# A change to a kernel

A Trainium2 kernel in Tile for eight cores. Each change is traced through the code before it is run; then its result is given, and at the end why.

## The inputs

From the reference program:

~~~python
D_MODEL = 1024
BATCH = 1
SEQ = 1024
DEPTH = 2
GRID_W = 64
CTX_LEN = 256
HEAD_DIM = 64
NA_HEADS = 6
NA_WIN_ROWS = 8
NA_WIN_COLS = 16
GQA_HEADS = 6
GQA_KV_HEADS = 2
Q_BLOCK = 128
ROPE_THETA = 10000.0
HG_HEADS = 4
HG_CHUNK = 64
LB_FLOOR = 1e-30
WA = NA_HEADS * HEAD_DIM
WB = GQA_HEADS * HEAD_DIM
WKV = GQA_KV_HEADS * HEAD_DIM
WC = HG_HEADS * HEAD_DIM
MIX_WIDTH = WA + WB + WC
COL_LAYOUT = (('a_k', WA), ('a_v', WA), ('b_k', WKV), ('b_v', WKV), ('c_f', WC), ('c_b', WC), ('c_i', WC),
              ('a_q', WA), ('b_q', WB), ('c_q', WC), ('c_g', WC))
KEY_SIDE_COLS = 2 * WA + 2 * WKV + 3 * WC
IN_COLS = KEY_SIDE_COLS + WA + WB + 2 * WC
D_FF = 2816
CONV_W = 3
N_MOD = 6
DEEPNORM_ALPHA = (2.0 * DEPTH) ** 0.25
DEEPNORM_BETA = (8.0 * DEPTH) ** -0.25
LN_EPS = 1e-6
RMS_EPS = 1e-6
kernel_name = 'hybrid_natten_gqa_hgrn2_dit_block'
_drawn_inputs = setup_float32
def setup_float32(seed: int = 0) -> dict:
    key = jax.random.key(0)
    ks = jax.random.split(key, 21)
    def nrm(k, shape, scale):
        return jax.random.normal(k, shape, jnp.float32) * scale
    D = D_MODEL
    return {
        'x': nrm(ks[0], (BATCH, SEQ, D), 1.0),
        'c': nrm(ks[1], (BATCH, D), 1.0),
        'ctx': nrm(ks[2], (BATCH, CTX_LEN, D), 1.0),
        'c_ctx': nrm(ks[3], (D,), 1.0),
        'w_ada': nrm(ks[4], (DEPTH, D, N_MOD * D), 0.5 * D ** -0.5),
        'b_ada': nrm(ks[5], (DEPTH, N_MOD * D), 0.02),
        'w_in': nrm(ks[6], (DEPTH, D, IN_COLS), D ** -0.5),
        'w_out': nrm(ks[7], (DEPTH, MIX_WIDTH, D), DEEPNORM_BETA * MIX_WIDTH ** -0.5),
        'na_rpb': nrm(ks[8], (DEPTH, NA_HEADS, 2 * NA_WIN_ROWS - 1, 2 * NA_WIN_COLS - 1), 0.1),
        'q_norm': 1.0 + nrm(ks[9], (DEPTH, HEAD_DIM), 0.02),
        'k_norm': 1.0 + nrm(ks[10], (DEPTH, HEAD_DIM), 0.02),
        'hg_lower_bound': 1.0 + nrm(ks[11], (DEPTH, 2, WC), 0.1),
        'hg_norm': 1.0 + nrm(ks[12], (DEPTH, HEAD_DIM), 0.02),
        'ln1_g': 1.0 + nrm(ks[13], (DEPTH, D), 0.02),
        'ln1_b': nrm(ks[14], (DEPTH, D), 0.02),
        'w_up': nrm(ks[15], (DEPTH, D, 2 * D_FF), D ** -0.5),
        'conv_w': nrm(ks[16], (DEPTH, CONV_W, 2 * D_FF), CONV_W ** -0.5),
        'conv_b': nrm(ks[17], (DEPTH, 2 * D_FF), 0.02),
        'w_down': nrm(ks[18], (DEPTH, D_FF, D), DEEPNORM_BETA * D_FF ** -0.5),
        'ln2_g': 1.0 + nrm(ks[19], (DEPTH, D), 0.02),
        'ln2_b': nrm(ks[20], (DEPTH, D), 0.02),
    }
def setup_float32(seed=0):
    import zlib
    import numpy as np
    out = dict(_drawn_inputs(seed))
    spreads = {}
    factors = {'ctx': 6.899,
     'c_ctx': 3.063,
     'b_ada': 5.545,
     'na_rpb': 64.0,
     'q_norm': 23.527,
     'k_norm': 21.982,
     'hg_lower_bound': 8.0,
     'hg_norm': 51.434,
     'conv_b': 8.0}
    for name, (base, spread) in spreads.items():
        noise = np.random.default_rng([zlib.crc32(name.encode()), seed]).standard_normal(out[name].shape)
        drawn = base * np.exp(spread * noise) if base else spread * noise
        out[name] = jnp.asarray(drawn.astype(out[name].dtype))
    for name, factor in factors.items():
        out[name] = (out[name] * factor).astype(out[name].dtype)
    return out
def setup_inputs():
    return {k: jnp.asarray(v).astype(jnp.bfloat16) for k, v in setup_float32(0).items()}
~~~

## The kernel

This version passes the check below. Parts that the changes do not touch are left out, as marked.

~~~python
from contextlib import ExitStack
import ml_dtypes
import numpy as np
import concourse.bass as bass
from concourse import mybir
F32 = mybir.dt.float32
BF = mybir.dt.bfloat16
I32 = mybir.dt.int32
AF = mybir.ActivationFunctionType
ALU = mybir.AluOpType
AX = mybir.AxisListType
GROUPS = [list(range(8))]
ALPHA = float((2.0 * 2) ** 0.25)
NEG = -1e30
ALLAX = ("core_a", "core_b", "hbm")
def input_shard_spec():
    return {
        "x": (None, ALLAX, None),
        "ctx": (None, ALLAX, None),
        "w_ada": (None, None, ALLAX),
        "b_ada": (None, ALLAX),
    }
def _constants():
    bf = ml_dtypes.bfloat16
    p = np.arange(128)
    ident = np.eye(128)
    ones = np.ones((128, 128))
    bd64 = (p[:, None] // 64 == p[None, :] // 64) / 64.0
# ... lines 29 to 38 left out
    sh, th = (s // 16) % 2, (t // 16) % 2
    m1 = [blk & (sh == 0) & (th == 1), blk & (sh == 1) & (th == 0)]
    half = s // 16 == t // 16
    m2 = [half & (s <= t), half & (s >= t)]
    cb = np.concatenate([ident, ones, bd64, m1[0], m1[1], m2[0], m2[1]], axis=1)
    g4 = (p[:, None] % 32 == p[None, :] % 32) / 1024.0
    rst = np.ones((128, 640))
    rst[:, ::32] = 0
    flip = np.zeros((128, 128))
    flip[p, 64 * (p // 64) + 63 - p % 64] = 1
    selh = np.zeros((128, 5, 4))
    selh[0, 0, 0] = selh[127, 0, 1] = 1
    for j in range(4):
        selh[32 * j, 1 + j, 2] = selh[32 * j + 31, 1 + j, 3] = 1
    cb = np.concatenate([cb, rst, flip, selh.reshape(128, 20)], axis=1)
# ... lines 54 to 114 left out
def kernel(tc, ins, outs, dbg=None):
# ... lines 116 to 118 left out
    cp = es.enter_context(tc.tile_pool(name="const", bufs=1))
    ring = es.enter_context(tc.tile_pool(name="ring", bufs=5))
    wk = es.enter_context(tc.tile_pool(name="work", bufs=1))
    pp = es.enter_context(tc.tile_pool(name="psum", bufs=1, space=bass.MemoryType.PSUM))
    dp = es.enter_context(tc.tile_pool(name="dram", bufs=1, space=bass.MemoryType.DRAM))
    V, S, G, T = nc.vector, nc.scalar, nc.gpsimd, nc.tensor
    def pA(dt=F32, w=1024):
        return pp.tile([128, w], dt, name="pA", tag="pA", bufs=2)
    def pB(dt=F32, w=512):
        return pp.tile([128, w], dt, name="pB", tag="pB", bufs=4)
    SHARE = {"aT": "GK", "GWw": "GW", "fg0": "GW", "fg1": "G2", "G2w": "G2", "bmw": "bm", "PPw": "PP", "ms": "cq", "tmc": "tcx", "Y": "rl", "rl": "rl", "fin": "ta", "hs": "tb", "hg": "attl", "x1l": "xl", "x2l": "xl",
             "xin": "xl", "cin": "xc", "x1c": "xc", "x2c": "xc", "rc": "tcx", "xn": "rl", "kht": "kht", "hmod": "hmod", "rr_t1": "rd",
             "cg": "osq2", "ors": "osq2", "rr_sq": "osq2", "rr_rs": "ta", "rr_qn": "tb", "h2": "hT", "bq": "G2", "convr": "khc",
             "misc": "xnc", "PC": "PB", "khat": "qx1", "cva": "g", "Pc": "g", "junk": "kk", "junkv": "qx1",  "PTc": "g", "ln1_g": "lng", "ln2_g": "lng", "XT": "ta",
             "ln1_b": "lnb", "ln2_b": "lnb", "ln1_gc": "lngc", "ln2_gc": "lngc", "ln1_bc": "lnbc", "ln2_bc": "lnbc",
             "misb": "attl", "qc": "khc"}
    BUFS = {"rl": 2, "P": 3, "PT": 3, "xl": 2, "xc": 2, "g": 5, "rd": 2, "osq2": 2, "PB": 2, "hT": 1, "sums": 3}
    def W(shape, dt, tag, bufs=1):
        tg = SHARE.get(tag, tag)
        return wk.tile(shape, dt, name=tag, tag=tg, bufs=BUFS.get(tg, bufs))
    def mm(o, lhsT, rhs, start=True, stop=True, **kw):
        return T.matmul(o, lhsT, rhs, start=start, stop=stop, skip_group_check=True, **kw)
# ... lines 141 to 148 left out
    def act_tables(n=6):
        return S.add_instruction(mybir.InstLoadActFuncSet(
            name=nc.get_next_instruction_name(), act_func_set_id=n, engine=mybir.EngineType.Activation, ins=[], outs=[]))
    def order(later, earlier):
        tc.add_manual_dep(raw(later), raw(earlier).name,
                          mybir.DependencyInfo(mybir.DependencyClass.NoSync, mybir.DependencyReason.SCHED_ONLY))
    def follow(later, earlier):
        tc.add_manual_dep(raw(later), raw(earlier).name,
                          mybir.DependencyInfo(mybir.DependencyClass.Sync, mybir.DependencyReason.DATA))
    warm_ps = [None]
    def warm(after, n=2):
        for j in range(n):
            x = mm(warm_ps[0][:, 0:512], ident, rst[:, 0:512])
            if j == 0:
                follow(x, after)
    def raw(i):
        return getattr(i, "inst", getattr(i, "ins", i))
# ... lines 166 to 169 left out
    cbi = cp.tile([128, 384], BF, name="cbi")
# ... lines 171 to 176 left out
    cf = cp.tile([128, cf_np.shape[1]], F32, name="cf")
    S.dma_start(cf[:], cfd[:])
    ident, ones, bd64 = (cbi[:, i * 128:(i + 1) * 128] for i in range(3))
    g4, identf, rotf = (cf[:, i * 128:(i + 1) * 128] for i in range(3))
    def rtile(nm):
        return ring.tile([128, 4096], BF, name=nm, tag="ring")
    sent = []
    hold = []
    def wload(o, i):
        x = nc.sync.dma_start(o, i)
        if len(sent) >= 3:
            follow(x, sent[-3])
        for h in hold:
            follow(x, h)
        sent.append(x)
    def load_wada(l):
        src = ins["w_ada"][l].rearrange("(k p) n -> p k n", p=128)
        w0 = rtile("wada0").rearrange("p (k n) -> p k n", k=8)
        w1 = rtile("wada1").rearrange("p (k n) -> p k n", k=8)
        for q in range(2):
            k = slice(4 * q, 4 * q + 4)
            wload(w0[:, k, :], src[:, k, 0:512])
        wload(w1[:, :, 0:256], src[:, :, 512:768])
        w = (w0, w1)
        b = w1[0:1, 0:3, 256:512]
        nc.sync.dma_start(b, ins["b_ada"][l:l + 1, :].rearrange("o (k n) -> o k n", n=256))
        return w, b
    def load_win(l, until=None):
        src = ins["w_in"][l].rearrange("(k p) n -> p k n", p=128)
        ts = [None] * 6
        for n, c in enumerate((0, 1, 2, 3, 4, 5)):
            if n == 1 and until is not None:
                hold[:] = [until]
            t = (rtile("win") if n < 5 else W([128, 4096], BF, "PPw")).rearrange("p (k n) -> p k n", k=8)
            for q in range(2):
                wload(t[:, 4 * q:4 * q + 4, :], src[:, 4 * q:4 * q + 4, 512 * c:512 * c + 512])
            ts[c] = t
        hold.clear()
        return ts
    def load_wout(l):
        src = ins["w_out"][l]
        t0 = rtile("wo0").rearrange("p (k n) -> p k n", k=4)
        t1 = rtile("wo1").rearrange("p (k n) -> p k n", k=4)
        for q in range(4):
            wload((t0, t1)[q // 2][:, 2 * (q % 2):2 * (q % 2) + 2, :], src[256 * q:256 * q + 256, :].rearrange("(k p) n -> p k n", p=128))
        return [t0[:, k, :] for k in range(4)] + [t1[:, k, :] for k in range(4)]
    def load_wup(l, slots):
        src = ins["w_up"][l].rearrange("(k p) n -> p k n", p=128)
        ts = []
        for c in range(11):
            t = (rtile("wup") if slots.get(c) is None else slots[c]).rearrange("p (k v n) -> p k v n", k=8, v=2)
            for v in range(2):
                wload(t[:, :, v, :], src[:, :, 2816 * v + 256 * c:2816 * v + 256 * c + 256])
            ts.append(t)
        return ts
    def load_wdn(l):
        src = ins["w_down"][l].rearrange("(k p) n -> p k n", p=128)
        res = []
        for c in range(6):
            n = 4 if c < 5 else 2
            t = rtile("wdn").rearrange("p (k n) -> p k n", k=4)
            for q in range(0, n, 2):
                wload(t[:, q:q + 2, :], src[:, 4 * c + q:4 * c + q + 2, :])
            res += [t[:, k, :] for k in range(n)]
        return res
    wada = load_wada(0)
    epsc = cp.tile([128, 2], F32, name="epsc")
    V.memset(epsc[:, 0:1], 1e-6)
    V.memset(epsc[:, 1:2], 1.0)
    eps, one = epsc[:, 0:1], epsc[:, 1:2]
    AQZ = cp.tile([128, 6, 160], BF, name="AQZ")
    BQZ = cp.tile([128, 2, 3, 160], BF, name="BQZ")
    kvk = cp.tile([128, 640], BF, name="kvk")
    kvv = cp.tile([128, 768], BF, name="kvv")
    cv = cp.tile([32, 768], BF, name="cv")
    qx0 = cp.tile([128, 4, 160], BF, name="qx0")
    kx0 = cp.tile([128, 4, 160], BF, name="kx0")
    Pbd = cp.tile([128, 3, 4, 128], BF, name="Pbd")
    Sbd = cp.tile([128, 2, 4, 128], BF, name="Sbd")
    attc = cp.tile([128, 2, 4, 32], BF, name="attc")
    vic = cp.tile([128, 256], BF, name="vic")
    V.memset(kvv[:], 1.0)
    V.memset(cv[:], 1.0)
    for t_ in (AQZ, BQZ, qx0, kx0, Pbd, Sbd, attc, vic):
        V.memset(t_[:], 0.0)
    pm = pB(BF, 1024)
    T.transpose(pm[:, 0:16], misc[0:16, :], ident[0:16, 0:16])
    sm = cp.tile([128, 48], F32, name="sm")
    sT = cp.tile([128, 8, 2], BF, name="sT")
# ... lines 266 to 273 left out
    def modulation_parts(l, wada, res):
        w, b = wada
        ms = W([2, 768], BF, "ms")
# ... lines 277 to 296 left out
        def pick(r, n):
            return ident[0:16, r:r + 1].broadcast_to([16, n])
        def gate(gi, after):
            r0, r1 = ((2, 3), (6, 7))[gi]
            g = W([128, 1024], BF, "gate%d" % gi)
            for q, (r_, c0, w_) in enumerate(((r0, 512, 256), (r1, 0, 256), (r1, 256, 512))):
                if q != 1:
                    pg = pB()
                mm(pg[:, 256 * (q % 2):256 * (q % 2) + w_], pick(2 * r_, 128), mg[:, c0:c0 + w_])
                if q:
                    order(S.copy(g[:, 512 * (q - 1):512 * q], pg[:]), after)
            gc = None
            if l == 0:
                pgc = pB()
                for j in range(4):
                    c0 = (512, 0, 256, 512)[j]
                    rr = r0 if j == 0 else r1
                    mm(pgc[32 * j:32 * j + 32, 0:256], pick(2 * rr + 1, 32), mg[:, c0:c0 + 256], tile_position=(0, 32 * j))
                gc = W([128, 256], BF, "gatec%d" % gi)
                S.copy(gc[:], pgc[:, 0:256])
            return g, gc
        def col(m, k, v, plus1=False):
            return (mT1 if plus1 else mT)[:, v, 8 * m + k:8 * m + k + 1]
        def cols(m, v, plus1=False):
            return (mT1 if plus1 else mT)[:, v, 8 * m:8 * m + 8]
        col.all = cols
        res.extend((col, gate))
    def modulation(l, wada):
        res = []
        for _ in modulation_parts(l, wada, res):
            pass
        return res
    def rowsum():
        return W([128, 2, 4], F32, "sums", 3)
    def rstd(nvar, after=None, scale=1.0):
        rs = W([128, 1], F32, "rs", 4)
        i_ = S.activation(rs[:], nvar, AF.Ln, bias=eps, scale=-scale)
        if after is not None:
            order(i_, after)
        S.activation(rs[:], rs[:], AF.Exp, scale=-0.5)
        return rs
    def square(x, acc, scale=1.0):
        junk = W([128, 768], BF, "junk")
        S.activation(junk[:, 0:x.shape[1]], x, AF.Square, scale=scale, accum_out=acc)
    def square_v(x, acc, scale):
        junk = W([128, 256], BF, "junkv")
        V.scalar_tensor_tensor(junk[:, 0:x.shape[1]], x, scale, x, ALU.mult, ALU.mult, accum_out=acc)
    def stats(s, n, after=None):
        t = W([128, 2], F32, "mq", 2)
        V.tensor_reduce(t[:], s[:, :, 0:n], AX.X, ALU.add)
        nv = W([128, 1], F32, "nv", 2)
        V.scalar_tensor_tensor(nv[:], t[:, 0:1], t[:, 0:1], t[:, 1:2], ALU.mult, ALU.subtract)
        V.tensor_scalar(nv[:], nv[:], 0.0, None, ALU.min)
        rs = rstd(nv[:], after, 2.0 ** -20)
        mv = W([128, 1], F32, "mv", 2)
        V.tensor_scalar(mv[:], t[:, 0:1], 1.0 / 1024, None, ALU.mult)
        return mv, rs
    def sums_ctx(s):
        pe = pB()
        mm(pe[:, 0:2], g4, s[:, :, 0])
        return pe
    def stats_ctx(pe, after=None):
        mv = W([128, 2], F32, "mvc", 2)
        e2 = W([128, 2], F32, "e2", 2)
        V.tensor_copy(e2[:], pe[:, 0:2])
        V.scalar_tensor_tensor(mv[:, 1:2], e2[:, 0:1], e2[:, 0:1], e2[:, 1:2], ALU.mult, ALU.subtract)
        V.tensor_scalar(mv[:, 1:2], mv[:, 1:2], 0.0, None, ALU.min)
        return e2, rstd(mv[:, 1:2], after)
    def input_stats(xl, xc):
        st = W([128, 2, 6], F32, "st")
        mv = W([128, 2], F32, "mvx")
        for q in range(2):
            V.bn_stats(st[:, q, :], xl[:, 512 * q:512 * q + 512])
        V.bn_aggr(mv[:], st[:].rearrange("p a b -> p (a b)"))
        rs = rstd(mv[:, 1:2], None, -1.0)
        V.bn_stats(st[:, 0, :], xc)
        mc = W([128, 2], F32, "mcx")
        V.bn_aggr(mc[:], st[:, 0, :])
        sc = rowsum()
        V.tensor_scalar(sc[:, 0, 0:1], mc[:, 0:1], 256.0, None, ALU.mult)
        V.scalar_tensor_tensor(mc[:, 1:2], mc[:, 0:1], mc[:, 0:1], mc[:, 1:2], ALU.mult, ALU.add)
        V.tensor_scalar(sc[:, 1, 0:1], mc[:, 1:2], 256.0, None, ALU.mult)
        return (mv, rs), sums_ctx(sc)
    last_mod = [None]
    def ln_modulate_T(xl, xc, col, m_shift, m_scale, dst, lat0, ctx0, dt, st=None, halo=False):
        if xc is not None:
            mvc, rsc = stats_ctx(st[1])
# ... lines 384 to 393 left out
        nb = W([128, 1], F32, "nb")
# ... lines 395 to 406 left out
        if halo:
# ... lines 408 to 416 left out
            with tc.collective(replica_groups=GROUPS, shared_outs=[hg[:]], sems=1) as cc:
                (s0,) = cc.sems
                cc.remote_dma_broadcast_einops(hg[:], hs[:], remote_sem=s0, repeat="R v f -> S (R v) f")
                cc.wait_inc(s0, 16, acquire=[hg[:]])
        for k in range(8):
            T.transpose(pts[k // 4][:, 128 * (k % 4):128 * (k % 4) + 128], xn[:, 128 * k:128 * k + 128], idn)
# ... lines 423 to 444 left out
        return halo_in
    def residual_ln(xl, xc, yl, yc, lng, lnb, outl, outc, gate, more=True, after=None):
        rl = W([128, 1024], F32, "rl")
        s = rowsum()
# ... lines 449 to 490 left out
    def norm_vectors():
        pm = pB(BF, 1024)
        T.transpose(pm[:, 0:14], misb[0:14, :], ident[0:14, 0:14])
        mt = cp.tile([128, 14], F32, name="mt")
        V.tensor_copy(mt[:], pm[:, 0:14])
        qg = cp.tile([128, 2], F32, name="qg")
        V.tensor_scalar(qg[:], mt[:, 0:2], 0.125, None, ALU.mult)
        kg = mt[:, 2:4]
        hgg = mt[:, 4:6]
        lbt = cp.tile([128, 20], F32, name="lbt")
# ... lines 501 to 507 left out
        V.tensor_scalar(lbt[:, 12:16], lbt[:, 12:16], 1e-30, None, ALU.max)
        V.tensor_tensor(lbt[:, 16:20], lbt[:, 4:8], lbt[:, 12:16], ALU.add)
        ln1mlb, lbm, lbc = lbt[:, 8:12], lbt[:, 12:16], lbt[:, 16:20]
        return kg, qg, hgg, ln1mlb, lbm, lbc
    xl, xc = xt[:], ct[:]
    mod_next = modulation(0, wada)
    cb = cp.tile([128, cb_np.shape[1] - 384], BF, name="cb")
    M1 = cb[:, 0:256].rearrange("p (d t) -> p d t", d=2)
    M2 = cb[:, 256:512].rearrange("p (d t) -> p d t", d=2)
    rst = cb[:, 512:1152]
    flip = cb[:, 1152:1280]
    selh = cb[:, 1280:1300].rearrange("p (j c) -> p j c", j=5)
    pcb = cp.tile([128, 648], BF, name="pcb")
    G.dma_start(pcb[:], pcbd[bass.ds(pid, 1), :, :].rearrange("o p n -> (o p) n"))
    pcf = cp.tile([128, 320], F32, name="pcf")
    G.dma_start(pcf[:], pcfd[bass.ds(pid, 1), :, :].rearrange("o p n -> (o p) n"))
    idx = cp.tile([1, 2], I32, name="idx")
    G.dma_start(idx[:], idxd[bass.ds(pid, 1), :])
    misb = W([14, 128], BF, "misb")
    row = 0
    for nm in ("q_norm", "k_norm", "hg_norm"):
        for hh in range(2):
# ... lines 530 to 533 left out
    cosT, sinT = pcf[:, 0:160], pcf[:, 160:320]
    G.dma_start(cb[:], cbd[:, 384:])
    wmt = cp.tile([17, 48], F32, name="wmt")
# ... lines 537 to 539 left out
    PAD = 160
    rpbp = dp.tile([1, 2 * PAD + 5580], BF, name="rpbp")
# ... lines 542 to 547 left out
        bm = W([128, 6, 640], BF, "bm")
# ... lines 549 to 567 left out
    def load_ln(l, which):
        r = []
        for nm in ("ln%d_g" % which, "ln%d_b" % which):
            t = W([128, 1024], BF, nm)
            G.dma_start(t[:], ins[nm][l].partition_broadcast(128))
            c = None
            if l == 0:
                c = W([128, 256], BF, nm + "c")
                for j in range(4):
                    G.dma_start(c[32 * j:32 * j + 32, :], ins[nm][l, 256 * j:256 * j + 256].partition_broadcast(32))
            r.append((t, c))
        return r
    win = load_win(0, got_mod[0])
    st_in = input_stats(xl, xc)
    for l in range(2):
        full = l == 0
        col, gate = mod_next
        hT = W([128, 8, 160], BF, "hT")
        ln_modulate_T(xl, xc, col, 0, 1, hT, 0, 128, F32, st_in)
        if l == 0:
            kg, qg, hgg, ln1mlb, lbm, lbc = norm_vectors()
        bm = load_bias(l)
# ... lines 590 to 592 left out
        def wblk(c0):
            t = win[c0 // 512]
            return lambda k: t[:, k, c0 % 512:c0 % 512 + 128]
        def proj(ps, wsel, n=160):
            for k in range(8):
                mm(ps, wsel(k), hT[:, k, 0:n], start=(k == 0), stop=(k == 7))
        pk = pB()
# ... lines 600 to 602 left out
        def rms_rope(ps, nb, gain, emit):
            n = nb * 160
            sq = W([128, 480], BF, "rr_sq")
            S.activation(sq[:, 0:n], ps, AF.Square)
            p2 = pB()
            mm(p2[:, 0:n], bd64, sq[:, 0:n])
            rsd = W([128, 480], F32, "rr_rs")
            S.activation(rsd[:, 0:n], p2[:, 0:n], AF.Ln, bias=eps)
            S.activation(rsd[:, 0:n], rsd[:, 0:n], AF.Exp, scale=-0.5)
            qn = W([128, 480], F32, "rr_qn")
            V.scalar_tensor_tensor(qn[:, 0:n], ps, gain, rsd[:, 0:n], ALU.mult, ALU.mult)
            p3 = pB()
            q3 = qn[:, 0:n].rearrange("p (b t) -> p b t", t=160)
            mm(p3[:, 0:n], rotf, qn[:, 0:n])
            t1 = W([128, 480], F32, "rr_t1")
            t1v = t1[:, 0:n].rearrange("p (b t) -> p b t", t=160)
            V.tensor_tensor(t1v, p3[:, 0:n].rearrange("p (b t) -> p b t", t=160),
                            sinT.unsqueeze(1).broadcast_to([128, nb, 160]), ALU.mult)
            V.tensor_tensor(q3, q3, cosT.unsqueeze(1).broadcast_to([128, nb, 160]), ALU.mult)
            emit(q3, t1v)
        pk = pB()
        proj(pk[:, 0:160], wblk(768))
        def emit_k(qnv, t1v):
            V.tensor_tensor(kvk[:, 480:640], qnv[:, 0, :], t1v[:, 0, :], ALU.add)
        rms_rope(pk[:, 0:160], 1, kg[:, l:l + 1], emit_k)
        pv = pB()
        for lo, hi, o in ((384, 512, 0), (512, 768, 128), (896, 1024, 384)):
            for k in range(8):
                mm(pv[:, o:o + hi - lo], hT[:, k, 0:128], win[lo // 512][:, k, lo % 512:lo % 512 + hi - lo],
                   start=(k == 0), stop=(k == 7))
        S.copy(kvv[:].rearrange("p (g h f) -> p g h f", g=4, h=3)[:, :, 0::2, :], pv[:].rearrange("p (g h f) -> p g h f", g=4, h=2))
        pv = pB()
        for lo, hi, o in ((384, 512, 0), (512, 768, 128), (896, 1024, 384)):
            for k in range(8):
                mm(pv[0:32, o:o + hi - lo], hT[:, k, 128:160], win[lo // 512][:, k, lo % 512:lo % 512 + hi - lo],
                   start=(k == 0), stop=(k == 7))
        kv_done = S.copy(cv[:].rearrange("p (g h f) -> p g h f", g=4, h=3)[:, :, 0::2, :], pv[0:32, :].rearrange("p (g h f) -> p g h f", g=4, h=2))
        GK = W([128, 8, 640], BF, "GK")
        GW = W([128, 8, 768], BF, "GW")
        GV = W([128, 2, 768], BF, "GV")
        with tc.collective(replica_groups=GROUPS, shared_outs=[GK[:], GW[:], GV[:]], sems=3) as cc:
            s0, s1, s2 = cc.sems
            cc.remote_dma_broadcast_einops(GK[:], kvk[:], remote_sem=s0, repeat="R p f -> S p R f")
            cc.remote_dma_broadcast_einops(GW[:], kvv[:], remote_sem=s1, repeat="R p f -> S p R f")
            cc.remote_dma_broadcast_einops(GV[:], cv[:].rearrange_multi_partition("(p e) f -> p e f", p=16),
                                           remote_sem=s2, repeat="R p e f -> S (R p) e f")
            cc.wait_inc(s0, 16, acquire=[GK[:]])
            cc.wait_inc(s1, 16, acquire=[GW[:]])
            cc.wait_inc(s2, 16, acquire=[GV[:]])
        if l == 0:
            pc = pB(BF, 1024)
            for i in range(4):
                T.transpose(pc[:, 88 * i:88 * i + 88], convr[:, i, :], ident[0:88, 0:88])
            cvt = cp.tile([128, 352], F32, name="cvt")
            V.tensor_copy(cvt[:], pc[:, 0:352])
            base = nc.tensor.value_load(idx[0:1, 0:1], min_val=0, max_val=3)
        g1, g2 = gate(0, kv_done), gate(1, kv_done)
        zc = W([128, 2, 320], F32, "g")
        for d in range(2):
            pz = pB()
# ... lines 663 to 684 left out
        def blk(a):
            return a.rearrange("p (b s) -> p b s", s=32)
# ... lines 687 to 697 left out
        V.tensor_tensor(khat[:].rearrange("p a t -> p (a t)"), t0[:], kk[:], ALU.mult)
        pv = pB()
        for k in range(8):
            mm(pv[:, 0:256], hT[:, k, 0:128], win[3][:, k, 0:256], start=(k == 0), stop=(k == 7))
        for k in range(8):
            mm(pv[0:32, 256:512], hT[:, k, 128:160], win[3][:, k, 0:256], start=(k == 0), stop=(k == 7))
        vi = W([128, 256], BF, "vi")
        S.copy(vi[:], pv[:, 0:256])
        S.copy(vic[0:32, :], pv[0:32, 256:512])
        nq = 160 if full else 128
        pq = pB()
        for b in range(3):
            proj(pq[:, 160 * b:160 * b + nq], wblk_any(win, 1792 + 128 * b), n=nq)
        pq3 = pq[:, 0:480].rearrange("p (b t) -> p b t", t=160)
        for hh in range(2):
            r = slice(64 * hh, 64 * hh + 64)
            S.mul(AQZ[r, hh::2, 0:nq], pq3[r, :, 0:nq], 0.125)
        pq = pB()
        for g in range(3):
            proj(pq[:, 160 * g:160 * g + 160], wblk_any(win, 2176 + 128 * g), n=160)
        def emit_q(qnv, t1v):
            for h in range(6):
                v, g = h // 3, h % 3
                d, r = slice(64 * v, 64 * v + 64), slice(64 * (h % 2), 64 * (h % 2) + 64)
                V.tensor_tensor(BQZ[d, v, g, 0:nq], qnv[r, h // 2, 0:nq], t1v[r, h // 2, 0:nq], ALU.add)
        rms_rope(pq[:, 0:480], 3, qg[:, l:l + 1], emit_q)
        pcq = pB()
        for t in range(2):
            proj(pcq[:, 160 * t:160 * t + 160], wblk(2560 + 128 * t))
        cq = W([128, 320], F32, "cq")
        S.mul(cq[:], pcq[:, 0:320], 0.125)
        pcg = pB()
        for t in range(2):
            proj(pcg[:, 160 * t:160 * t + 160], wblk(2816 + 128 * t))
        cg = W([128, 320], F32, "cg")
        sg = W([128, 320], F32, "sg")
        V.tensor_copy(cg[:], pcg[:, 0:320])
        if full:
            wada = load_wada(1)
        wout = load_wout(l)
        MX = W([128, 8, 160], BF, "MX")
        KC = W([128, 4, 2, 128], BF, "KC")
        for e in range(2):
            S.copy(KC[:, :, e, :].rearrange("p b (r t) -> p b r t", r=8),
                   GK[:].rearrange("p r (b t) -> p b r t", b=4)[:, :, :, 128 + e:160:2])
        def kwin(t, b):
            return GK[:, bass.ds(base + t, 1), 160 * b:160 * b + 128].rearrange("p o t -> p (o t)")
        def vwin(t, c):
            return GW[:, bass.ds(base + t, 1), c:128 + c].rearrange("p o t -> p (o t)")
        def kctx(b):
            return KC[:, b, :, :].rearrange("p e t -> p (e t)")
        PP = W([128, 5120], BF, "PP")
        Ps = [PP[:, 1280 * i:1280 * i + 1280] for i in range(2)]
        PTs = [PP[:, 2560 + 1280 * i:3840 + 1280 * i].rearrange("p (t q) -> p t q", t=10) for i in range(2)]
        def extra():
# ... lines 753 to 764 left out
            for j in range(5):
                pu = pB()
                for i in range(4):
                    tl = i % 2
                    if j < 4:
                        r0 = 32 * j
                        mm(pu[:, 128 * i:128 * i + 128], kht[r0:r0 + 32, 128 * i:128 * i + 128],
                           vi[r0:r0 + 32, 128 * tl:128 * tl + 128], tile_position=(r0, 0))
                    else:
                        mm(pu[:, 128 * i:128 * i + 128], khc[:, 128 * i:128 * i + 128],
                           vic[0:32, 128 * tl:128 * tl + 128], tile_position=(0, 0))
                for hh in range(2):
                    r = slice(64 * hh, 64 * hh + 64)
                    dst = Uc[r, j, :, :] if j < 4 else gs[r, 256:512].rearrange("p (i v) -> p i v", i=4)
                    S.copy(dst, pu[r, :].rearrange("p (i v) -> p i v", i=4)[:, :, r])
                if j % 2:
# ... lines 781 to 807 left out
            with tc.collective(replica_groups=GROUPS, shared_outs=[G2[:]], sems=1) as cc:
                (s0,) = cc.sems
                cc.remote_dma_broadcast_einops(G2[:], gs[:], remote_sem=s0, repeat="R p f -> S p R f")
                cc.wait_inc(s0, 16, acquire=[G2[:]])
            cqb = cq[:].unsqueeze(1).broadcast_to([128, 2, 320])
            def two(a):
                return a.rearrange("p (d n) -> p d n", d=2)
            t1 = W([128, 640], F32, "g")
            S.activation(t1[:], bb[:], AF.Exp)
            D = W([128, 640], F32, "g")
# ... lines 818 to 856 left out
            if full:
# ... lines 858 to 864 left out
                P = W([128, 768], BF, "Pc")
# ... lines 866 to 871 left out
                PT = W([128, 6, 128], BF, "PTc")
# ... lines 873 to 884 left out
                for hh in range(2):
# ... lines 886 to 891 left out
                    for g in range(3):
                        h = 3 * hh + g
                        V.tensor_tensor(MX[64 * (h % 2):64 * (h % 2) + 64, 3 + h // 2, 128:160], pob[r, hh, g, :], rdc[r, 3 + g], ALU.mult)
                yield
            attl = W([128, 2, 4, 128], BF, "attl")
            for hh in range(2):
                r = slice(64 * hh, 64 * hh + 64)
                ta = W([128, 512], F32, "ta")
                tb = W([128, 512], F32, "tb")
                for lev, tt_, M in ((0, ta, M1), (1, tb, M2)):
                    qx, kx = lv[lev]
                    ps = pB()
                    for i in range(4):
                        mm(ps[:, 128 * i:128 * i + 128], kx[r, i, 0:128], qx[r, i, 0:128], tile_position=(64 * hh, 0))
                    for d in range(2):
                        V.tensor_tensor(tt_[:, 256 * d:256 * d + 256].rearrange("p (i t) -> p i t", i=2),
                                        ps[:, 256 * d:256 * d + 256].rearrange("p (i t) -> p i t", i=2),
                                        M[:, d:d + 1, :].broadcast_to([128, 2, 128]), ALU.mult)
                    yield
                G.tensor_tensor(attl[:, hh, :, :].rearrange("p i t -> p (i t)"), ta[:], tb[:], ALU.add)
                if full:
                    ps = pB()
                    for lev in range(2):
                        qx, kx = lv[lev]
                        for i in range(4):
                            mm(ps[0:32, 128 * lev + 32 * i:128 * lev + 32 * i + 32], kx[r, i, 128:160], qx[r, i, 128:160],
                               tile_position=(64 * hh, 0))
                    tc_ = W([32, 2, 128], F32, "tcx")
                    for lev, M in ((0, M1), (1, M2)):
                        for d in range(2):
                            V.tensor_tensor(tc_[:, lev, 64 * d:64 * d + 64].rearrange("p (i t) -> p i t", i=2),
                                            ps[0:32, 128 * lev + 64 * d:128 * lev + 64 * d + 64].rearrange("p (i t) -> p i t", i=2),
                                            M[0:32, d:d + 1, 0:32].broadcast_to([32, 2, 32]), ALU.mult)
                    G.tensor_tensor(attc[0:32, hh, :, :].rearrange("p i t -> p (i t)"), tc_[:, 0, :], tc_[:, 1, :], ALU.add)
                yield
            X17 = W([128, 4, 17], F32, "X17")
            hi = G2[:, :, 512:520].rearrange("p r i -> p i r")
            lo = G2[:, :, 520:528].rearrange("p r i -> p i r")
            V.tensor_tensor(X17[:, :, 0:8], hi[:, 4:8], lo[:, 4:8], ALU.add)
            V.tensor_tensor(X17[:, :, 8:16], hi[:, 0:4], lo[:, 0:4], ALU.add)
            V.memset(X17[:, :, 16:17], -30000.0)
            ni = 24 if full else 16
# ... lines 934 to 937 left out
            XT = W([17, 512], F32, "XT")
# ... lines 939 to 947 left out
            def scaled(q):
                Y = W([128, 8, 4, 64], BF, "Y")
                for i in range(4):
                    src = G2[:, :, (0 if q == 1 else 256) + 64 * i:(0 if q == 1 else 256) + 64 * i + 64]
                    eng = G if i % 2 else V
                    eng.tensor_tensor(Y[:, :, i, :], src,
                                      wwe[:, i, 8 * q:8 * q + 8].unsqueeze(2).broadcast_to([128, 8, 64]), ALU.mult)
                return Y
            Y = scaled(0)
            yield
            for q in range(ni // 8):
# ... lines 959 to 962 left out
                Y = Yn
# ... lines 964 to 983 left out
            for tl in range(2):
# ... lines 985 to 988 left out
                for d in range(2):
                    i = 2 * d + tl
                    for j in ((1, 2, 3) if d == 0 else (0, 1, 2)):
                        mm(o[:, 32 * j:32 * j + 32], Pbd[:, j - 1 if d == 0 else 2 - j, i, :], qh4[:, i, 32 * j:32 * j + 32], False, False)
                for hh in range(2):
                    h = 2 * tl + hh
                    for d in range(2):
                        mm(o[64 * hh:64 * hh + 64, :], vi[:, 64 * h:64 * h + 64], attl[:, hh, 2 * d + tl, :], False,
                           d == 1, tile_position=(0, 64 * hh))
                if full:
                    o = pof[:, 160 * tl + 128:160 * tl + 160]
                    for d in range(2):
                        i = 2 * d + tl
                        mm(o, Sbd[:, 1, i, :], qh4[:, i, 128:160], d == 0, False)
                    for hh in range(2):
                        h = 2 * tl + hh
# ... lines 1005 to 1051 left out
        def soft(i, st):
            mx, ps, px = st
            P, PT = Ps[i % 2], PTs[i % 2]
# ... lines 1055 to 1064 left out
        def weighted(i, po):
            PT = PTs[i % 2]
# ... lines 1067 to 1077 left out
        ex_ = extra()
# ... lines 1079 to 1107 left out
        aT = W([128, 22, 162], BF, "aT")
# ... lines 1109 to 1111 left out
        py = [pA() for _ in range(2)]
# ... lines 1113 to 1126 left out
        x1l = W([128, 1024], F32, "x1l")
# ... lines 1128 to 1130 left out
        NH = 164 if full else 130
# ... lines 1132 to 1140 left out
        def cw(j, t):
            i = (2 * l + j // 2) * 88 + (j % 2) * 44 + t
            return cvt[:, i:i + 1]
        def up(ps, f, cols, out):
            for v in range(2):
                for k in range(8):
                    mm(ps[:, 164 * v:164 * v + 164][:, out], wup[f // 2][:, k, v, 128 * (f % 2):128 * (f % 2) + 128],
                       cols(k), k == 0, k == 7)
# ... lines 1149 to 1213 left out
    es.close()
def wblk_any(win, c0):
    t = win[c0 // 512]
    assert c0 % 512 + 128 <= 512
    return lambda k: t[:, k, c0 % 512:c0 % 512 + 128]
~~~

## The check

Each version is built for the chip and then run in the instruction-level simulator with its race detector on. The run must end, and the outputs must be finite and agree with the reference within bounds. A version can fail by a data race, a semaphore race, a deadlock, NaN or inf, wrong values, a read of memory that it has not written, or a refusal by the build. The simulator fills memory that was never written with NaN and refuses most reads of bytes that still belong to an earlier tile. Tile gives a tile its slot at its first write; tiles of one tag take their slots in the order in which the code first writes them, while other ready work may be reordered; a deadlock over slots is found when the kernel is built. The race detector takes semaphore waits and drains, with what follows from them, as order. Queue order serves between TensorE's matmuls and transposes, except in the row-tile case below; on another engine it does not order a compute instruction's write after an earlier compute instruction's read, whatever the distance. It also counts as data races, when nothing orders them, two engines on one PSUM bank and 32-partition quadrant, reads included; two matmuls from different row tiles of one tiling mode into one bank and quadrant; and two Pool instructions in which different Q7 cores both read or both write the same 16 partitions, the cores being counted from each operand's start partition. A wait on an engine's compute instruction covers its earlier compute instructions. Most reads of SBUF or PSUM bytes last written under another tensor's name are refused, padding included.

## Change 1, to the kernel above

~~~diff
--- before.py
+++ after.py
@@ -40,7 +40,11 @@
     m1 = [blk & (sh == 0) & (th == 1), blk & (sh == 1) & (th == 0)]
     half = s // 16 == t // 16
     m2 = [half & (s <= t), half & (s >= t)]
-    cb = np.concatenate([ident, ones, bd64, m1[0], m1[1], m2[0], m2[1]], axis=1)
+    mp = np.zeros((128, 4, 32))
+    for i, m in enumerate(m1 + m2):
+        for q in range(4):
+            mp[32 * q:32 * q + 32, i] = m[32 * q:32 * q + 32, 32 * q:32 * q + 32]
+    cb = np.concatenate([ident, ones, bd64, mp.reshape(128, 128)], axis=1)
     g4 = (p[:, None] % 32 == p[None, :] % 32) / 1024.0
     rst = np.ones((128, 640))
     rst[:, ::32] = 0
@@ -512,11 +516,10 @@
     xl, xc = xt[:], ct[:]
     mod_next = modulation(0, wada)
     cb = cp.tile([128, cb_np.shape[1] - 384], BF, name="cb")
-    M1 = cb[:, 0:256].rearrange("p (d t) -> p d t", d=2)
-    M2 = cb[:, 256:512].rearrange("p (d t) -> p d t", d=2)
-    rst = cb[:, 512:1152]
-    flip = cb[:, 1152:1280]
-    selh = cb[:, 1280:1300].rearrange("p (j c) -> p j c", j=5)
+    masks = cb[:, 0:128].rearrange("p (m t) -> p m t", m=4)
+    rst = cb[:, 128:768]
+    flip = cb[:, 768:896]
+    selh = cb[:, 896:916].rearrange("p (j c) -> p j c", j=5)
     pcb = cp.tile([128, 648], BF, name="pcb")
     G.dma_start(pcb[:], pcbd[bass.ds(pid, 1), :, :].rearrange("o p n -> (o p) n"))
     pcf = cp.tile([128, 320], F32, name="pcf")
@@ -578,6 +581,7 @@
             r.append((t, c))
         return r
     win = load_win(0, got_mod[0])
+    win_sent = list(sent)
     st_in = input_stats(xl, xc)
     for l in range(2):
         full = l == 0
@@ -611,32 +615,40 @@
             S.activation(rsd[:, 0:n], rsd[:, 0:n], AF.Exp, scale=-0.5)
             qn = W([128, 480], F32, "rr_qn")
             V.scalar_tensor_tensor(qn[:, 0:n], ps, gain, rsd[:, 0:n], ALU.mult, ALU.mult)
-            p3 = pB()
-            q3 = qn[:, 0:n].rearrange("p (b t) -> p b t", t=160)
-            mm(p3[:, 0:n], rotf, qn[:, 0:n])
-            t1 = W([128, 480], F32, "rr_t1")
-            t1v = t1[:, 0:n].rearrange("p (b t) -> p b t", t=160)
-            V.tensor_tensor(t1v, p3[:, 0:n].rearrange("p (b t) -> p b t", t=160),
-                            sinT.unsqueeze(1).broadcast_to([128, nb, 160]), ALU.mult)
-            V.tensor_tensor(q3, q3, cosT.unsqueeze(1).broadcast_to([128, nb, 160]), ALU.mult)
-            emit(q3, t1v)
+            def rotate():
+                p3 = pB()
+                q3 = qn[:, 0:n].rearrange("p (b t) -> p b t", t=160)
+                mm(p3[:, 0:n], rotf, qn[:, 0:n])
+                t1 = W([128, 480], F32, "rr_t1")
+                t1v = t1[:, 0:n].rearrange("p (b t) -> p b t", t=160)
+                V.tensor_tensor(t1v, p3[:, 0:n].rearrange("p (b t) -> p b t", t=160),
+                                sinT.unsqueeze(1).broadcast_to([128, nb, 160]), ALU.mult)
+                V.tensor_tensor(q3, q3, cosT.unsqueeze(1).broadcast_to([128, nb, 160]), ALU.mult)
+                emit(q3, t1v)
+            return rotate
         pk = pB()
         proj(pk[:, 0:160], wblk(768))
         def emit_k(qnv, t1v):
             V.tensor_tensor(kvk[:, 480:640], qnv[:, 0, :], t1v[:, 0, :], ALU.add)
-        rms_rope(pk[:, 0:160], 1, kg[:, l:l + 1], emit_k)
+        rotate = rms_rope(pk[:, 0:160], 1, kg[:, l:l + 1], emit_k)
         pv = pB()
         for lo, hi, o in ((384, 512, 0), (512, 768, 128), (896, 1024, 384)):
             for k in range(8):
                 mm(pv[:, o:o + hi - lo], hT[:, k, 0:128], win[lo // 512][:, k, lo % 512:lo % 512 + hi - lo],
                    start=(k == 0), stop=(k == 7))
-        S.copy(kvv[:].rearrange("p (g h f) -> p g h f", g=4, h=3)[:, :, 0::2, :], pv[:].rearrange("p (g h f) -> p g h f", g=4, h=2))
+        kvv_done = S.copy(kvv[:].rearrange("p (g h f) -> p g h f", g=4, h=3)[:, :, 0::2, :], pv[:].rearrange("p (g h f) -> p g h f", g=4, h=2))
+        rotate()
         pv = pB()
-        for lo, hi, o in ((384, 512, 0), (512, 768, 128), (896, 1024, 384)):
-            for k in range(8):
-                mm(pv[0:32, o:o + hi - lo], hT[:, k, 128:160], win[lo // 512][:, k, lo % 512:lo % 512 + hi - lo],
-                   start=(k == 0), stop=(k == 7))
-        kv_done = S.copy(cv[:].rearrange("p (g h f) -> p g h f", g=4, h=3)[:, :, 0::2, :], pv[0:32, :].rearrange("p (g h f) -> p g h f", g=4, h=2))
+        for k in range(8):
+            for j, c in enumerate((384, 512, 640, 896)):
+                mm(pv[32 * j:32 * j + 32, 0:128], hT[:, k, 128:160], win[c // 512][:, k, c % 512:c % 512 + 128],
+                   start=(k == 0), stop=(k == 7), tile_position=(0, 32 * j))
+        for j in range(4):
+            V.tensor_copy(cv[:, 192 * j:192 * j + 192].rearrange("p (h f) -> p h f", h=3)[:, 0::2, :],
+                                    pv[32 * j:32 * j + 32, 0:128].rearrange("p (h f) -> p h f", h=2))
+        if full:
+            x = G.tensor_copy(kvk[0:1, 0:1], kvk[0:1, 0:1])
+            follow(x, win_sent[-3])
         GK = W([128, 8, 640], BF, "GK")
         GW = W([128, 8, 768], BF, "GW")
         GV = W([128, 2, 768], BF, "GV")
@@ -656,7 +668,7 @@
             cvt = cp.tile([128, 352], F32, name="cvt")
             V.tensor_copy(cvt[:], pc[:, 0:352])
             base = nc.tensor.value_load(idx[0:1, 0:1], min_val=0, max_val=3)
-        g1, g2 = gate(0, kv_done), gate(1, kv_done)
+        g1, g2 = gate(0, kvv_done), gate(1, kvv_done)
         zc = W([128, 2, 320], F32, "g")
         for d in range(2):
             pz = pB()
@@ -700,10 +712,13 @@
         for k in range(8):
             mm(pv[:, 0:256], hT[:, k, 0:128], win[3][:, k, 0:256], start=(k == 0), stop=(k == 7))
         for k in range(8):
-            mm(pv[0:32, 256:512], hT[:, k, 128:160], win[3][:, k, 0:256], start=(k == 0), stop=(k == 7))
+            for j in range(4):
+                mm(pv[32 * j:32 * j + 32, 256:320], hT[:, k, 128:160], win[3][:, k, 64 * j:64 * j + 64],
+                   start=(k == 0), stop=(k == 7), tile_position=(0, 32 * j))
         vi = W([128, 256], BF, "vi")
         S.copy(vi[:], pv[:, 0:256])
-        S.copy(vic[0:32, :], pv[0:32, 256:512])
+        for j in range(4):
+            S.copy(vic[0:32, 64 * j:64 * j + 64], pv[32 * j:32 * j + 32, 256:320])
         nq = 160 if full else 128
         pq = pB()
         for b in range(3):
@@ -720,26 +735,30 @@
                 v, g = h // 3, h % 3
                 d, r = slice(64 * v, 64 * v + 64), slice(64 * (h % 2), 64 * (h % 2) + 64)
                 V.tensor_tensor(BQZ[d, v, g, 0:nq], qnv[r, h // 2, 0:nq], t1v[r, h // 2, 0:nq], ALU.add)
-        rms_rope(pq[:, 0:480], 3, qg[:, l:l + 1], emit_q)
+        rotate = rms_rope(pq[:, 0:480], 3, qg[:, l:l + 1], emit_q)
         pcq = pB()
         for t in range(2):
             proj(pcq[:, 160 * t:160 * t + 160], wblk(2560 + 128 * t))
         cq = W([128, 320], F32, "cq")
-        S.mul(cq[:], pcq[:, 0:320], 0.125)
+        cq_copy = S.mul(cq[:], pcq[:, 0:320], 0.125)
         pcg = pB()
         for t in range(2):
             proj(pcg[:, 160 * t:160 * t + 160], wblk(2816 + 128 * t))
         cg = W([128, 320], F32, "cg")
         sg = W([128, 320], F32, "sg")
         V.tensor_copy(cg[:], pcg[:, 0:320])
+        rotate()
+        KC = W([128, 4, 2, 128], BF, "KC")
+        for e in range(2):
+            kc_copy = S.copy(KC[:, :, e, :].rearrange("p b (r t) -> p b r t", r=8),
+                   GK[:].rearrange("p r (b t) -> p b r t", b=4)[:, :, :, 128 + e:160:2])
+            order(kc_copy, cq_copy)
         if full:
+            hold[:] = [kc_copy]
             wada = load_wada(1)
         wout = load_wout(l)
+        hold.clear()
         MX = W([128, 8, 160], BF, "MX")
-        KC = W([128, 4, 2, 128], BF, "KC")
-        for e in range(2):
-            S.copy(KC[:, :, e, :].rearrange("p b (r t) -> p b r t", r=8),
-                   GK[:].rearrange("p r (b t) -> p b r t", b=4)[:, :, :, 128 + e:160:2])
         def kwin(t, b):
             return GK[:, bass.ds(base + t, 1), 160 * b:160 * b + 128].rearrange("p o t -> p (o t)")
         def vwin(t, c):
@@ -893,37 +912,34 @@
                         h = 3 * hh + g
                         V.tensor_tensor(MX[64 * (h % 2):64 * (h % 2) + 64, 3 + h // 2, 128:160], pob[r, hh, g, :], rdc[r, 3 + g], ALU.mult)
                 yield
-            attl = W([128, 2, 4, 128], BF, "attl")
+            attl = W([128, 2, 4, 32], BF, "attl")
+            def masked(ps, dst, n):
+                ta = W([128, 256], F32, "ta")
+                V.tensor_tensor(ta[0:n].rearrange("p (m i t) -> p m i t", m=4, i=2),
+                                ps[0:n, 0:256].rearrange("p (m i t) -> p m i t", m=4, i=2),
+                                masks[0:n].unsqueeze(2).broadcast_to([n, 4, 2, 32]), ALU.mult)
+                G.tensor_tensor(dst.rearrange("p i t -> p (i t)"), ta[0:n, 0:128], ta[0:n, 128:256], ALU.add)
             for hh in range(2):
                 r = slice(64 * hh, 64 * hh + 64)
-                ta = W([128, 512], F32, "ta")
-                tb = W([128, 512], F32, "tb")
-                for lev, tt_, M in ((0, ta, M1), (1, tb, M2)):
+                ps = pB()
+                for lev in range(2):
                     qx, kx = lv[lev]
-                    ps = pB()
                     for i in range(4):
-                        mm(ps[:, 128 * i:128 * i + 128], kx[r, i, 0:128], qx[r, i, 0:128], tile_position=(64 * hh, 0))
-                    for d in range(2):
-                        V.tensor_tensor(tt_[:, 256 * d:256 * d + 256].rearrange("p (i t) -> p i t", i=2),
-                                        ps[:, 256 * d:256 * d + 256].rearrange("p (i t) -> p i t", i=2),
-                                        M[:, d:d + 1, :].broadcast_to([128, 2, 128]), ALU.mult)
-                    yield
-                G.tensor_tensor(attl[:, hh, :, :].rearrange("p i t -> p (i t)"), ta[:], tb[:], ALU.add)
+                        o = 128 * lev + 32 * i
+                        for j in range(4):
+                            t = slice(32 * j, 32 * j + 32)
+                            mm(ps[t, o:o + 32], kx[r, i, t], qx[r, i, t], tile_position=(64 * hh, 32 * j))
+                masked(ps, attl[:, hh], 128)
+                yield
                 if full:
                     ps = pB()
                     for lev in range(2):
                         qx, kx = lv[lev]
                         for i in range(4):
-                            mm(ps[0:32, 128 * lev + 32 * i:128 * lev + 32 * i + 32], kx[r, i, 128:160], qx[r, i, 128:160],
-                               tile_position=(64 * hh, 0))
-                    tc_ = W([32, 2, 128], F32, "tcx")
-                    for lev, M in ((0, M1), (1, M2)):
-                        for d in range(2):
-                            V.tensor_tensor(tc_[:, lev, 64 * d:64 * d + 64].rearrange("p (i t) -> p i t", i=2),
-                                            ps[0:32, 128 * lev + 64 * d:128 * lev + 64 * d + 64].rearrange("p (i t) -> p i t", i=2),
-                                            M[0:32, d:d + 1, 0:32].broadcast_to([32, 2, 32]), ALU.mult)
-                    G.tensor_tensor(attc[0:32, hh, :, :].rearrange("p i t -> p (i t)"), tc_[:, 0, :], tc_[:, 1, :], ALU.add)
-                yield
+                            o = 128 * lev + 32 * i
+                            mm(ps[0:32, o:o + 32], kx[r, i, 128:160], qx[r, i, 128:160], tile_position=(64 * hh, 0))
+                    masked(ps, attc[0:32, hh], 32)
+                    yield
             X17 = W([128, 4, 17], F32, "X17")
             hi = G2[:, :, 512:520].rearrange("p r i -> p i r")
             lo = G2[:, :, 520:528].rearrange("p r i -> p i r")
@@ -993,8 +1009,10 @@
                 for hh in range(2):
                     h = 2 * tl + hh
                     for d in range(2):
-                        mm(o[64 * hh:64 * hh + 64, :], vi[:, 64 * h:64 * h + 64], attl[:, hh, 2 * d + tl, :], False,
-                           d == 1, tile_position=(0, 64 * hh))
+                        for j in range(4):
+                            t = slice(32 * j, 32 * j + 32)
+                            mm(o[64 * hh:64 * hh + 64, t], vi[t, 64 * h:64 * h + 64], attl[t, hh, 2 * d + tl, :], False,
+                               d == 1, tile_position=(32 * j, 64 * hh))
                 if full:
                     o = pof[:, 160 * tl + 128:160 * tl + 160]
                     for d in range(2):
~~~

### Trace

1. The hunks, in order.
 - Constants: the four 128-wide masks in `cb` become `mp`, 4 x 32 columns.
 - `cb` views: `masks` 0:128, `rst` 128:768, `flip` 768:896, `selh` 896:916.
 - `win_sent = list(sent)` after `load_win(0, ...)`.
 - `rms_rope` returns `rotate`, run later. `cv` is projected by column tiles into four quadrants of one `pB`. A Pool copy of `kvk[0:1, 0:1]` follows `win_sent[-3]`.
 - `gate` is ordered after `kvv_done`.
 - `vic` is projected by column tiles into `pv[:, 256:320]`.
 - The query `rotate` is deferred; `KC` moves up; `hold` delays `load_wada(1)` and `load_wout`.
 - `attl` shrinks to [128,2,4,32]; `masked` uses tag `ta`, and the `tb` and `tcx` tiles here go.
 - The `attl` product into `o` is split into four 32-row matmuls.

2. Are the mask columns right? The width is 384+128+640+128+20 = 1300, and `cb` holds 1300-384 = 916, so `selh` ends exactly there. `mp[32q:32q+32, i]` takes diagonal block q of mask i. In `masked`, m = 0..3 covers 64 columns each. A score sits at 128*lev+32*i with i = 2d+tl, that is 64*(2*lev+d)+32*tl. So m = 2*lev+d, matching `m1 + m2`. For lev=1, i=3, the offset is 224: m=3, tl=1. The definition of `blk` is left out; `half` is visibly confined to 16-element blocks. The sum of `ta[0:n, 0:128]` and `ta[0:n, 128:256]` adds the levels. This agrees.

3. Does the deferred key rotation lose its operands? `qn` is tag `tb` with one buffer. Between its write and `rotate()` come only the `pv` group and its copy, neither of which uses `tb`. `p3` takes a later `pB`; with four slots, `pk`, `p2`, `pv`, `p3` are the last four, and the first two have their readers issued already. For the queries the sequence is `pq`, `p2`, `pcq`, `pcg`, `p3`: the fifth needs a slot that has come free, and the last reader of `pq` is the `qn` product, traced before. No slot waits on something behind it.

4. Does `cv` get the same values? Starts 384, 512, 640, 896 give `win[0]` at 384, `win[1]` at 0, 128 and 384, each 128 wide. These are the old ranges in the old output order. Group j goes to `cv[:, 192*j:...]` at heads 0 and 2, which is what the old g/h view wrote. `start=(k == 0)` for j=0..3 hits quadrants 0..3 separately: by the Trainium skill's PSUM page, `first_mm` clears one bank times the quadrants written, so the interleaved groups do not clear each other's bits. All have K=128 and positions (0,32j): one row tile and different column tiles. The VectorE copies read PSUM and write SBUF partitions 0:32, one PSUM input each, which is legal. The ones in the middle head come from the untouched `V.memset(cv[:], 1.0)`.

5. Does the `vic` projection damage `vi`? `pv[:, 0:256]` is complete when k=0 of the second group clears the bits of the bank. Only bits are cleared, not data, and nothing accumulates into columns 0:256 afterwards. The copies move quadrant j to `vic[0:32, 64j:64j+64]`, and `win[3]` columns 64j match. The row tile is (0, ...) throughout. Sound.

6. Can the new waits form a circle? `load_win` makes 12 transfers, so `win_sent[-3]` is the second half of block c=4. Its ring slot was a `wada` tile; five slots hold two `wada` and then `win` 0..2, and blocks 3 and 4 wait for modulation only. Modulation needs nothing from the Pool copy, so the key broadcast is merely delayed. The copied byte of `kvk` has its writer before, in the left-out lines by the first `pk`; that line is not visible, though the broadcast of all of `kvk` needs it equally. `kc_copy` needs `GK` received and follows `cq_copy`; `cq` depends on `win`, not on `wada`. The held loads need `win` slots, whose readers come earlier. No cycle is seen.

7. Are the score matmuls legal? For hh=0, j=0..3: lhsT `kx[0:64, i, 32j:32j+32]`, output `ps[32j:32j+32, o:o+32]`, position (0,32j). For hh=1 the position is (64,32j), with a fresh `ps = pB()`. Within one tile only one row tile writes, so the two hh never share a bank while live. Every quadrant's 256 columns are written by lev 0..1 and i 0..3 before `masked` reads. `masked` then writes `attl[:, hh]` on partitions 0:128, all of it. `ta` has one buffer; the second trip's VectorE write waits for the Pool read of the first. `attc` still receives rows 0:32 only.

8. Is the split product into `o` ordered? The new lines are `for j in range(4):`, `t = slice(32 * j, 32 * j + 32)` and `mm(o[64 * hh:64 * hh + 64, t], vi[t, 64 * h:64 * h + 64], attl[t, hh, 2 * d + tl, :], False, d == 1, tile_position=(32 * j, 64 * hh))`. First trip, tl=0, hh=0, d=0: j=0 has K=32 on partitions 0:32, M=64, position (0,0), writing partitions 0:64, columns 0:32. j=1 has position (32,0), writing partitions 0:64, columns 32:64. j=3 has position (96,0), columns 96:128. Then d=1, j=0 returns to (0,0).

9. Which bank is `o`? Its definition in this loop is left out; the full branch slices `pof[:, 160 * tl + 128:...]`, and the neighbouring `Pbd` matmul writes `o[:, 32 * j:32 * j + 32]`. So `o` is 128 columns of one accumulator, and 128 fp32 columns of one matmul output as used before lie in one bank. The four j therefore address one bank and quadrants 0 and 1 for hh=0, quadrants 2 and 3 for hh=1, from row tiles 0, 32, 64 and 96.

10. Does anything separate them? Columns 0:32 and 32:64 are disjoint, so no data dependency arises from the bytes. The values would be right: masks are block diagonal, so block j of `attl` meets only rows t of `vi`. But the Trainium skill's PSUM page states that different row tiles cannot access one bank at once and that software must order them, disjoint columns included, with a collision error as the result. Between TensorE instructions only queue order is present, which does not serve across row tiles; the printed lines add no `follow` or semaphore between j=0 and j=1. All four have the same 32x64 tile shape, so the tiling mode is one. The earlier `pu` code with `tile_position=(r0, 0)` opens a fresh `pB` per j, so there each row tile had its own bank. Here that is not so.

11. Another place of the same kind? `cv`, `vic` and the scores keep one row tile per bank. Only step 8's loop mixes them, and it runs in both layers on every core.

12. Weighing: masks, projections, waits and slots close. Step 8 places matmuls from four row tiles in one bank and quadrant back to back, with nothing but queue order between, on every schedule. The forecast is that the build succeeds and the race detector reports a PSUM conflict between two matmuls on `o`. The remaining doubt is in unseen lines and in the wait handling of left-out code.

Verdict before the run: it fails with a data race (chance of passing: 7 in 100).

### Result

The version failed with a data race.

~~~text
concourse.bass_interp.WorkerRaceCondition: Worker process crashed during simulation: 1 (exit code 1), 2 (exit code 1), 3 (exit code 1), 4 (exit code 1), 5 (exit code 1), 6 (exit code 1), 7 (exit code 1), 8 (exit code 1)
Worker 1 raised bass_rust.PsumBankConflict: PSUM bank conflict (core 0): PE WRITE(pB_1491) and the earlier PE WRITE(pB_1491) both use PSUM bank 3, partitions 0-31, and nothing orders them: the earlier instruction is PE instruction #1439 and engine PE is only synchronized with PE instructions through #1403. PSUM collision: two Tensor Engine matmuls from different row tiles (stationary operands at SBUF partitions 0 and 32, tiling mode 32x64) write the same PSUM bank quadrant (partitions 0-63 and 0-63) without ordering. The PE array runs different row tiles of one tiling mode concurrently; on trn [cut]
Prior Instruction I-1500 :  PE Matmult out=[dt.float32@pB_1491_set:[[512, 64], [1, 32]]] in=[dt.bfloat16@attl_1139_set:[[256, 32], [1, 32]], dt.bfloat16@vi_636_set:[[256, 32], [1, 64]]] start_tensor_calc=False stop_tensor_calc=False tile_size=(32, 64) tile_position=(0, 0) ldweights=False  layer=timed_kernel
Current Instruction I-1501 :  PE Matmult out=[dt.float32@pB_1491_set+32:[[512, 64], [1, 32]]] in=[dt.bfloat16@attl_1139_set+8192:[[256, 32], [1, 32]], dt.bfloat16@vi_636_set+8192:[[256, 32], [1, 64]]] start_tensor_calc=False stop_tensor_calc=False tile_size=(32, 64) tile_position=(32, 0) ldweights=False  layer=timed_kernel
Prior Instruction Traceback:
File "kernel.py", line 1107, in kernel
next(ex_, None)
File "kernel.py", line 1014, in extra
mm(o[64 * hh:64 * hh + 64, t], vi[t, 64 * h:64 * h + 64], attl[t, hh, 2 * d + tl, :], False,
File "kernel.py", line 144, in mm
return T.matmul(o, lhsT, rhs, start=start, stop=stop, skip_group_check=True, **kw)
~~~

## Trying a fix

Steps 8 to 10 found this: I-1500 and I-1501 are trips `j=0` and `j=1` of the split product, row tiles 0 and 32, mode 32x64, on `pB_1491`, bank 3. The repair needs one row tile: a full-height product over block-diagonal `attl`. The message is cut after "on trn".

~~~diff
--- before.py
+++ after.py
@@ -913,5 +913,6 @@
                         V.tensor_tensor(MX[64 * (h % 2):64 * (h % 2) + 64, 3 + h // 2, 128:160], pob[r, hh, g, :], rdc[r, 3 + g], ALU.mult)
                 yield
-            attl = W([128, 2, 4, 32], BF, "attl")
+            attl = W([128, 2, 4, 128], BF, "attl")
+            V.memset(attl[:], 0.0)
             def masked(ps, dst, n):
                 ta = W([128, 256], F32, "ta")
@@ -919,5 +920,7 @@
                                 ps[0:n, 0:256].rearrange("p (m i t) -> p m i t", m=4, i=2),
                                 masks[0:n].unsqueeze(2).broadcast_to([n, 4, 2, 32]), ALU.mult)
-                G.tensor_tensor(dst.rearrange("p i t -> p (i t)"), ta[0:n, 0:128], ta[0:n, 128:256], ALU.add)
+                for j, part in enumerate(dst):
+                    a = ta[32 * j:32 * j + 32].rearrange("p (l i t) -> p l i t", l=2, i=4)
+                    V.tensor_tensor(part, a[:, 0, :, :], a[:, 1, :, :], ALU.add)
             for hh in range(2):
                 r = slice(64 * hh, 64 * hh + 64)
@@ -930,5 +933,5 @@
                             t = slice(32 * j, 32 * j + 32)
                             mm(ps[t, o:o + 32], kx[r, i, t], qx[r, i, t], tile_position=(64 * hh, 32 * j))
-                masked(ps, attl[:, hh], 128)
+                masked(ps, [attl[32 * j:32 * j + 32, hh, :, 32 * j:32 * j + 32] for j in range(4)], 128)
                 yield
                 if full:
@@ -939,5 +942,5 @@
                             o = 128 * lev + 32 * i
                             mm(ps[0:32, o:o + 32], kx[r, i, 128:160], qx[r, i, 128:160], tile_position=(64 * hh, 0))
-                    masked(ps, attc[0:32, hh], 32)
+                    masked(ps, [attc[0:32, hh, :, :]], 32)
                     yield
             X17 = W([128, 4, 17], F32, "X17")
@@ -1010,8 +1013,6 @@
                     h = 2 * tl + hh
                     for d in range(2):
-                        for j in range(4):
-                            t = slice(32 * j, 32 * j + 32)
-                            mm(o[64 * hh:64 * hh + 64, t], vi[t, 64 * h:64 * h + 64], attl[t, hh, 2 * d + tl, :], False,
-                               d == 1, tile_position=(32 * j, 64 * hh))
+                        mm(o[64 * hh:64 * hh + 64, :], vi[:, 64 * h:64 * h + 64], attl[:, hh, 2 * d + tl, :], False,
+                           d == 1, tile_position=(0, 64 * hh))
                 if full:
                     o = pof[:, 160 * tl + 128:160 * tl + 160]
~~~

The product then has K=128 and only column tiles. `attl` is 2048 bytes per partition again, its size in the passing kernel, while `cb` stays 768 bytes smaller, so space should hold. The memset zeroes the off-diagonal blocks, and the adds move from Pool to VectorE because quarter-height Pool outputs would pair different Q7 cores with the same partitions. The risk left is a later fault, or wrong values, that the stopped run hid. Chance of passing: 82 in 100.

The patched version passed the check.

The pass confirms that the products on `o` no longer conflict, and that nothing the stopped run hid fails this check; the patched version was not run on a chip. The patch cures the fault without ordering row tiles by waits. A single row tile is one repair and not the only one: a PSUM tile of its own for each row tile, or a semaphore wait between them, would also meet the rule. It gives up the split product, the smaller `attl` and the adds on Pool; moving the `attc` add, whose output starts at partition 0, was not tested alone. The printed code shows no other place to mend.

## Why change 1 failed

The Trainium skill's PSUM page gives the deciding rule: different row tiles may not access one PSUM bank at once, and software must order them. Before the change each of these products took all 128 partitions of `vi` and `attl` with `tile_position=(0, 64 * hh)`, so no two row tiles met in the bank.

A chip would be harmed too: that page measured the collision error for such pairs from four fp32 columns per matmul on, and these have 32.

The trace in hindsight. Steps 8 to 10 decided it, with queue order alone between the four row tiles. Step 9 inferred the bank because the definition of `o` is left out; the message settles that both writes use one bank of one `pB` tile. The doubt in step 12 about left-out waits is settled for this pair.

Step 6 leaves something out in "five slots hold two `wada` and then `win` 0..2, and blocks 3 and 4 wait for modulation only": each transfer also follows the third one before it, by `follow(x, sent[-3])`. `load_win` also sets `hold[:] = [until]` at `n == 1` when `until` is given, as it is here, so blocks 1 to 5 all follow `until`. Its "copied byte" is one bf16 element, which is two bytes. The fault is untouched by this, and the patched version keeps these waits and passed.

To carry over. When matmuls use several row tiles, for example after a split along the contraction rows, check that no two from different row tiles of one tiling mode write the same PSUM bank and quadrant without a wait between them, even at disjoint columns, since TensorE queue order does not separate row tiles.
